# A change to a kernel

A Trainium2 kernel in raw Bass. Each change is traced through the code before it is run; then its result is given, and at the end why.

## The inputs

From the reference program:

~~~python
D_MODEL = 2048
BATCH = 1
SEQ = 256
DEPTH = 1
HEAD_DIM = 128
N_MIX_HEADS = D_MODEL // HEAD_DIM
A_HEADS = N_MIX_HEADS // 4
B_HEADS = (N_MIX_HEADS - A_HEADS) // 2
C_HEADS = N_MIX_HEADS - A_HEADS - B_HEADS
A_DK = HEAD_DIM
A_DV = HEAD_DIM
A_W = A_HEADS * A_DK
B_W = B_HEADS * HEAD_DIM
C_W = C_HEADS * HEAD_DIM
MIX_W = A_W + B_W + C_W
IN_SPLITS = [A_W, A_W, A_W, A_W, B_W, B_W, B_W, B_HEADS, C_W, C_W, C_W]
IN_COLS = sum(IN_SPLITS)
A_CHUNK = 64
B_Q_BLOCK = 128
C_BLOCK = 256
C_TOPK = 3
C_Q_BLOCK = 64
D_FF = 5632
CONV_W = 3
PLE_DIM = 256
EPS = 1e-6
TINY = 1e-30
NEG = -1e30
MIX_WIDTH = D_MODEL
BLOCK = 128
SWA_HEADS = 16
SWA_KV_HEADS = 2
SWA_HEAD_DIM = 64
SWA_GROUP = SWA_HEADS // SWA_KV_HEADS
WINDOW = 128
REL_BUCKETS = 32
REL_MAX_DIST = 128
MLA_HEADS = 8
MLA_Q_RANK = 384
MLA_KV_RANK = 128
MLA_NOPE_DIM = 128
MLA_ROPE_DIM = 64
MLA_V_DIM = 128
MLA_QK_DIM = MLA_NOPE_DIM + MLA_ROPE_DIM
ROPE_THETA = 10000.0
D_FF_2 = 4 * D_MODEL
OFF_SWA_Q = 0
def setup_inputs(seed=0):
    out = dict(first_inputs(seed))
    for name, value in second_inputs(seed + 1).items():
        if name != "x":
            out[name + "_2"] = value
    return out
def setup_inputs(seed=0):
    import zlib
    import numpy as np
    out = dict(_drawn_inputs(seed))
    spreads = {}
    factors = {'attn_norm': 3.946,
     'fox_bf': 4.395,
     'hgrn_onorm': 8.0,
     'fox_qnorm': 8.0,
     'fox_knorm': 8.0,
     'moba_qnorm': 8.0,
     'moba_knorm': 8.0,
     'ffn_norm': 4.233,
     'conv_b': 8.0,
     'ple_norm': 64.0,
     'b_mod_2': 5.096,
     'attn_norm_g_2': 8.0,
     'swa_sinks_2': 200.0,
     'rel_bias_2': 12.301,
     'mla_q_norm_g_2': 31.587,
     'mla_kv_norm_g_2': 38.469,
     'mlp_norm_g_2': 22.836,
     'final_norm_g_2': 21.845}
    for name, (base, spread) in spreads.items():
        noise = np.random.default_rng([zlib.crc32(name.encode()), seed]).standard_normal(out[name].shape)
        drawn = base * np.exp(spread * noise) if base else spread * noise
        out[name] = __import__('jax').numpy.asarray(drawn.astype(out[name].dtype))
    for name, factor in factors.items():
        out[name] = (out[name] * factor).astype(out[name].dtype)
    return out
~~~

## The kernel

This version passes the check below. Parts that the changes do not touch are left out, as marked.

~~~python
from contextlib import ExitStack
import numpy as np
import concourse.bass as bass
from concourse import mybir
F32 = mybir.dt.float32
F32R = mybir.dt.float32r
ACT = mybir.ActivationFunctionType
ALU = mybir.AluOpType
AX = mybir.AxisListType
P = 128
T = 256
DM = 2048
KB = DM // P
EPS = 1e-6
TINY = 1e-30
NEG = -1e30
HD = 128
A_H, B_H, C_H = 4, 6, 6
D_FF = 5632
D_FF2 = 8192
SWA_H, SWA_D, SWA_KV = 16, 64, 2
MLA_H, MLA_N, MLA_R = 8, 128, 64
MLA_QR, MLA_KVR = 384, 128
# ... lines 24 to 31 left out
U_A, U_B, U_C = 16, 19, 18
# ... lines 33 to 35 left out
U_IN2 = 15
# ... lines 37 to 39 left out
UNITS = U_A + U_B + U_C + 2 * U_OUT + U_FFN1 + U_PLEP + U_PLEG + U_IN2 + U_UQ + U_UKV + 2 * U_OUT + U_FFN2
RAW = 4
HS = 4
LOOK = 3
NMOD = 2 * 6 * KB
MOD_SLOTS = 2
COLS = {}
# ... lines 47 to 53 stand in the diff
def stages(*names):
    return {n: i + 1 for i, n in enumerate(names)}
class Counts:
    def __init__(self, eng, **start):
        self.eng, self.n, self.i, self.per = eng, dict(start), None, {}
    def val(self, name, value):
        step = self.per.get(name, 0)
        return value + self.i * step if step else value
    def loop(self, times, body, **per):
        before = dict(self.n)
# ... lines 64 to 85 left out
def build(nc, a):
    ctx = ExitStack()
    with ctx:
        base = [16512]
        def at(name, shape, off_kb, dt=F32):
            return nc.alloc_sbuf_tensor_at(name, shape, dt, offset=base[0] + int(off_kb * 1024))
# ... lines 92 to 108 left out
        sec = at("sec", [P, 37, T], 144)
# ... lines 110 to 114 left out
        S0, S1 = 0, 19
        ident = at("ident", [P, P], 181)
        ones = at("ones", [P, P], 181.5)
        dist = at("dist", [P, T], 182)
        causal = at("causal", [P, T], 183)
        par = at("par", [P, NPAR], 184)
# ... lines 121 to 123 left out
        small = at("small", [P, 64], 187.125)
        stat = lambda J, n: small[:, 8 * (J % 3) + 2 * n:8 * (J % 3) + 2 * n + 2]
        fqt = small[:, 24:24 + 2 * B_H]
        gsc = at("gsc", [P, 2], 187.375)
        T0 = 187.5
# ... lines 129 to 138 left out
        kq = at("kq", [P, A_H, T], T0 + 4)
        atd = at("atd", [P, 2, 512], T0 + 8)
        at01 = at("at01", [P, 512], T0 + 12)
        vtok = at("vtok", [P, 2, 512], T0 + 14)
        hmask = at("hmask", [P, 8, P], 128 + 8)
        prob = at("prob", [P, 3, 3 * P], T0)
        probT = at("probT", [P, 2, 3 * P], T0 + 4.5)
        vt = at("vt", [P, 2 * P], T0 + 9)
# ... lines 147 to 154 stand in the diff
        hsqh = at("hsqh", [P, 2, 512], T0 + 10, F32R)
        hrs = at("hrs", [P, T], T0 + 4)
        hpair = at("hpair", [P, T], T0 + 5, F32R)
        strip = at("strip", [P, 2 * B_H - 1 + P], T0 + 19, F32R)
        apair = at("apair", [P, T], T0 + 1, F32R)
        pick = at("pick", [P, 2 * B_H], T0 + 19.625, F32R)
# ... lines 161 to 189 left out
        PS = [ctx.enter_context(nc.psum_tensor(f"ps{i}", [P, 512], F32)) for i in range(8)]
# ... lines 191 to 194 left out
        s_round, s_split, s_used, s_evac = map(sem, ("hi_rounded", "lo_ready", "half_used", "block_taken"))
        s_modl = [sem(f"mod_loaded{i}") for i in range(MOD_SLOTS)]
        s_modu, s_mod = sem("mod_used"), sem("mod_ready")
        s_dch = sem("dve_chain")
# ... lines 199 to 207 left out
        s_pick, s_fT, s_fq = sem("selectors_ready"), sem("gate_sums_transposed"), sem("gate_sums_by_query")
# ... lines 209 to 214 left out
        s_hsq, s_hss, s_hrms, s_hr, s_hb, s_hn, s_qk = map(sem, (
# ... lines 216 to 220 left out
        s_vT, s_vt, s_fa, s_fv = map(sem, ("v_transposed", "v_tokens", "gate_act", "gate_dve"))
# ... lines 222 to 234 left out
        cols = lambda name: par[:, COLS[name][0]:COLS[name][0] + COLS[name][1]]
# ... lines 236 to 238 left out
        FIRST = {}
# ... lines 240 to 265 left out
            if kind == "quad":
                return [(2 * h + b, [(4 * b + k, k) for k in range(4)], True, True) for b in range(2)]
            raise ValueError(kind)
        NBLK = {"full": 1, "eight": 2, "quad": 4}
        XPAIR = [xs[:, k, :, :] for k in range(KB)]
        XFFN = XPAIR[0:8] + [xc[:, k, :, :] for k in range(8)]
# ... lines 272 to 281 stand in the diff
        SCALED["ffn2"] = SCALED["in2"] + U_IN2
        hpairs = lambda buf, n=CH: [buf[:, j, :, :] for j in range(n)]
        EARLY_SUMS = 2
        FIRST_BLOCKS, ENTRY_SUMS = 4, {5: (0, 1), 6: (2,), 7: (3,)}
        MOD_UNIT = 5
        JOB_LAG = 3
        LEVELS = LVL + [128]
        FOX_V, FOX_J, MOBA_N = 7, 13, 2 * U_C - 9
# ... lines 290 to 302 left out
        LATE_MODS = 18
# ... lines 304 to 307 left out
        swa_steps = lambda i: [s for s, at_half in enumerate(SWA_STEP) if at_half == i]
        mla_steps = lambda i: share(MLA_H + JOB_LAG, i, MLA_J, 2 * U_OUT - 1)
        out_taken = lambda steps, i: [j - JOB_LAG for j in steps(i) if j >= JOB_LAG]
        qt = lambda t: slice(t * P, (t + 1) * P)
        into = lambda j: strip[:, 2 * B_H - 1 - j:2 * B_H - 1 - j + P]
        spread = lambda j: pick[:, j:j + 1].to_broadcast([P, P])
        low_rows = lambda n: slice(32, 32 + n)
        acc_cols = lambda t, first, n: acc[t][first // 1024][:, first % 1024:first % 1024 + n]
# ... lines 316 to 327 stand in the diff
                                          (spread(h), fkey[:, 0:keys(t)])],
                        bias=causal, scale=1.0, slope=None, sink=None, row=lambda t: fqt[:, B_H * t + h:B_H * t + h + 1],
                        v=[vfox[:, q, h * P:(h + 1) * P] for q in range(2)], rows=slice(0, P), out=mix[:, A_H + h, :])
        def moba_job(h):
            return dict(scores=lambda t: [(sec[:, S1 + h, qt(t)], sec[:, S1 + C_H + h, 0:keys(t)])],
                        bias=dist, scale=None, slope=SLOPES[h], sink=None,
                        v=[vmoba[:, q, h * P:(h + 1) * P] for q in range(2)], rows=slice(0, P), out=mix[:, A_H + B_H + h, :])
# ... lines 335 to 363 left out
        def _(sp):
            def load_x(g):
                sp.dma_start(x[:, 4 * g:4 * g + 4, :], a["x"][:, 4 * g:4 * g + 4, :]).then_inc(s_x[g], 16)
            sp.dma_start(par[:, :], a["par"]).then_inc(s_par, 16)
# ... lines 368 to 380 left out
            rounds, rest = divmod(UNITS - RAW, RAW)
# ... lines 382 to 398 left out
        def _(pool):
# ... lines 400 to 424 left out
            pool.wait_ge(s_used, 2 * FIRST["in2"][0])
# ... lines 426 to 438 left out
            pool.wait_ge(s_used, 2 * (FIRST["ffn2"][0] + 2 * CH))
            pool.dma_start(finrow[:, :], row(a["fin"])).then_inc(s_finr, 16)
        @block.tensor
        def _(pe):
            c, low_next = Counts(pe, h=0, b=0, hp=0), [False]
            def high_run(kind, src, half, hh, b, opens):
                hi = wh[:, hh % HS, :]
# ... lines 446 to 476 left out
            def unit(kind, src, xwait=None, between=None, joined=False, split=False, paired=False, turn=True):
# ... lines 478 to 481 left out
                for half in range(2):
# ... lines 483 to 486 left out
                    hi, lo = wh[:, hh % HS, :], wl[:, hh % HS, :]
                    for bi, tiles, first, last in gemm_blocks(kind, half):
# ... lines 489 to 491 left out
                        for n, (t, k) in enumerate(tiles):
                            if xwait is not None and (half == 0 or kind == "full"):
# ... lines 494 to 511 left out
                        if not joined and not split:
                            pe.wait_ge(s_split, c.val("h", hh + 1))
                            for n, (t, k) in enumerate(tiles):
                                m = nc.tensor.matmul(out[:, 0:T], lo[:, t * P:(t + 1) * P], src[k][:, 0, :], start=False,
                                                     stop=last and n == len(tiles) - 1, skip_group_check=True)
                    m.then_inc(s_used, 1)
                    c.n["h"] += 1
# ... lines 519 to 525 stand in the diff
                    pe.wait_ge(s_split, hh + 1)
# ... lines 527 to 539 stand in the diff
                    m.then_inc(s_used, 1)
                    c.n["h"] += 1
                if e == of - 1:
                    c.n["b"] += TOK_BANKS[width]
            def square_sums(n, i=0):
                pe.wait_ge(s_sqs, SUMS(n) + i + 1)
                nc.tensor.matmul(PS[4][:, 0:T], ones[:, :], summed_to(n, i), start=i == 0, stop=i == (0 if n else 3)).then_inc(s_ssq, 1)
            def head_norm(m, i):
# ... lines 548 to 556 left out
                if 6 <= i < 9:
                    pe.wait_ge(s_hr, m + 1)
                    for j in (2 * i - 12, 2 * i - 11):
                        if j >= 4:
                            pe.wait_ge(s_hn, 6 * m + j - 3)
# ... lines 562 to 594 left out
            def level(lv):
                pe.wait_ge(s_hv, HV[f"kq{lv}"] if lv else HV["silu_q"])
                for t in range(2 if lv < 128 else 1):
                    for h in range(A_H):
                        ks = (kq if lv else kk)[:, h, qt(t)]
# ... lines 600 to 602 left out
            def hgrn(i):
# ... lines 604 to 612 left out
                if i == H_END + 1:
                    pe.wait_ge(s_ha, HA["at01"])
                    pe.wait_ge(s_evac, FIRST["B"][1])
# ... lines 616 to 633 left out
            def first_blocks():
                for h in range(2 * FIRST_BLOCKS):
# ... lines 636 to 638 left out
                    hi, lo = wh[:, h % HS, :], wl[:, h % HS, :]
# ... lines 640 to 642 left out
                    for g in range(2):
                        low = []
                        for k in range(4 * g, 4 * g + 4):
# ... lines 646 to 648 left out
                            last = q == 1 and k == 7
# ... lines 650 to 670 left out
            def projection(u, between):
                if u in TOK:
                    token_unit(u, between)
                else:
                    unit("full", XPAIR, between=between, split=u in SPLIT_COLS)
            for u in range(FIRST_BLOCKS, U_A + U_B):
# ... lines 677 to 691 stand in the diff
                projection(U_A + U_B + u, lambda q: fox(2 * u + q))
            def moba(i):
                for j in moba_steps(i):
                    if j == JOB_LAG:
                        pe.wait_ge(s_evac, FIRST["out"][1])
                    if j == 0:
                        pe.wait_ge(s_hn, 12)
# ... lines 699 to 705 left out
            def down(buf, between=lambda i: None, last=False):
                c.n["hp"] += CH
                pe.wait_ge(s_h, c.n["hp"])
                for g in range(4):
# ... lines 710 to 713 left out
                    for i, (e, ts) in enumerate([(e, (t,)) for t in range(2) for e in range(4)] if apart else
# ... lines 715 to 719 left out
                        for n in range(2):
                            k = 2 * e + n
                            hi, lo = (w[:, hh % HS, 512 * n:512 * (n + 1)] for w in (wh, wl))
# ... lines 723 to 741 left out
            def sums_back(m):
                pe.wait_ge(s_evac, FIRST["ffn1"][1] + 2 * CH * NC1 + CH * (NC1 - 1) + CH_LAST + 2 * (m // 2 + 1))
# ... lines 744 to 766 left out
            for _ in range(2 * U_PLEP):
                hh, b = c.n["h"], c.n["b"]
                pe.wait_ge(s_split, hh + 1)
                for q in range(2):
                    pe.wait_ge(s_evac, b + q - 3)
                    for r in range(2):
                        out = PS[(b + q) % 4][:, r * T:(r + 1) * T]
                        for k in range(2):
                            w = slice((4 * q + 2 * r + k) * P, (4 * q + 2 * r + k + 1) * P)
                            hi, lo = wh[:, hh % HS, w], wl[:, hh % HS, w]
# ... lines 777 to 795 left out
            def swa(i):
                if i == 4:
                    square_sums(N_ATTN2)
                if i == VT_AT:
                    pe.wait_ge(s_rr, 1)
                    pe.wait_ge(s_evac, FIRST["in2"][1] + SWA_V + 1)
# ... lines 802 to 804 left out
                if i == LAT + 1:
# ... lines 806 to 810 left out
                    nc.tensor.matmul(PS[7][:, T:2 * T], ones[:, :], hsq4[:, 3, :], start=True, stop=True).then_inc(s_hss, 1)
# ... lines 812 to 823 left out
            for n in range(2 * (U_UQ + U_UKV)):
# ... lines 825 to 845 left out
                for q in range(nb):
                    pe.wait_ge(s_evac, b + q - 3)
                    if n in VALUE_HALF:
                        out, xh, xl = PS[(b + q) % 4], src[0][:, 0, qt(q)], src[0][:, 1, qt(q)]
                        hi, lo = wh[:, hh % HS, 0:512], wl[:, hh % HS, 0:512]
# ... lines 851 to 854 left out
                    for r in range(2):
                        out = PS[(b + q) % 4][:, r * T:(r + 1) * T]
                        for k, pair in enumerate(src):
                            t = (2 * q + r) * len(src) + k
                            hi, lo = wh[:, hh % HS, t * P:(t + 1) * P], wl[:, hh % HS, t * P:(t + 1) * P]
# ... lines 860 to 884 left out
        def _(act):
# ... lines 886 to 914 left out
            def half_copy(tmps):
                u = c.n["u"]
                c.n["u"] += 1
                if u in TOK:
                    width, e, of = TOK[u][2:]
# ... lines 920 to 956 left out
            def root(n):
                act.wait_ge(s_ssq, SUMS(n + 1))
                nc.scalar.activation(RSTD[n][:, 0:T], PS[4][:, 0:T], ACT.Sqrt, scale=1.0 / DM, bias=col("eps")).then_inc(s_rms, 1)
# ... lines 960 to 972 left out
            def his(phase, dsts, srcs):
                act.wait_ge(s_used, 2 * FIRST[phase][0])
                for d, s in zip(dsts, srcs):
                    nc.scalar.activation(d[:, 0, :], s, ACT.Copy).then_inc(s_yh, 1)
            def add_bias(phase, j, dst, fn=ACT.Identity):
                act.wait_ge(s_scl, SCALED[phase] + j + 1)
                nc.scalar.activation(dst, tb[:, j % 2, 0:T], fn, bias=tb[:, j % 2, T:T + 1]).then_inc(s_evac, 1)
            def head_norm(m, s0, i):
# ... lines 981 to 987 left out
                if i == 4:
                    act.wait_ge(s_hss, 6 * m + 6)
                    nc.scalar.activation(hrs[:, :], PS[6][:, 0:T], ACT.Sqrt, scale=1.0 / HD, bias=col("eps")).then_inc(s_hrms, 1)
            def job_step(j0, make, n, j):
                if 0 <= j - 3 < n:
                    d, J = make(j - 3), j0 + j - 3
                    act.wait_ge(s_pv, J + 1)
                    nc.scalar.activation(d["out"], PS[7][d["rows"], 0:T], ACT.Copy).then_inc(s_oe, 1)
                if 0 <= j - 2 < n:
# ... lines 997 to 1000 left out
                    nc.scalar.activation(probT[:, J % 2, :], PS[6][:, 0:3 * P], ACT.Copy).then_inc(s_pt, 1)
# ... lines 1002 to 1022 left out
            def entry(i):
# ... lines 1024 to 1027 left out
                if i == 2:
                    act.wait_ge(s_c, 16)
                    nc.scalar.activation(cexp[:, :], crow[:, :], ACT.Exp, scale=-1.0).then_inc(s_cact, 1)
# ... lines 1031 to 1035 left out
            def hgrn(i):
                k, r = divmod(i - H_LV, H_STEP)
                if i == H_EXP:
                    act.wait_ge(s_scl, A_H)
                    nc.scalar.activation(kq[:, :, :], f4, ACT.Exp, scale=-1.0).then_inc(s_ha, 1)
                    act.wait_ge(s_hv, HV["lb_d"])
                    nc.scalar.activation(small[:, 20:24], small[:, 16:20], ACT.Exp).then_inc(s_ha, 1)
                if i == H_LN:
                    act.wait_ge(s_hv, HV["ln_in"])
                    nc.scalar.activation(f4, f4, ACT.Ln)
                    nc.scalar.activation(kq[:, :, :], kq[:, :, :], ACT.Ln, scale=1.0 / LN_SPLIT).then_inc(s_ha, 1)
                if i == H_SIGQ:
                    act.wait_ge(s_hv, HV["w_free_q"])
                    act.wait_ge(s_scl, 2 * A_H)
                    nc.scalar.activation(kq[:, :, :], q4, ACT.Sigmoid).then_inc(s_ha, 1)
                if i == H_GATE:
                    act.wait_ge(s_scl, SCALED["B"])
                    nc.scalar.activation(gsig[:, :, :], g4, ACT.Sigmoid).then_inc(s_ha, 1)
                if r == 1 and 0 <= k < len(LEVELS):
                    act.wait_ge(s_hv, HV[f"dec{LEVELS[k]}"])
                    nc.scalar.activation(kq[:, :, :], kq[:, :, :], ACT.Exp).then_inc(s_ha, 1)
                if i == H_END:
                    act.wait_ge(s_hp, HP["lvl128"])
                    nc.scalar.activation(at01[:, :], PS[4][:, :], ACT.Copy).then_inc(s_ha, 1)
# ... lines 1060 to 1065 left out
                if i == H_END + 2:
                    act.wait_ge(s_hp, HP["var"])
                    nc.scalar.activation(kk[:, 0, :], PS[4][:, 0:T], ACT.Sqrt, scale=1.0 / HD, bias=col("eps")).then_inc(s_ha, 1)
# ... lines 1069 to 1074 left out
            for u in range(FIRST_BLOCKS, U_A):
                step(between=lambda q: hgrn(2 * u + q), first=low_half_a)
            for u in range(U_A, U_A + U_B):
                step(between=lambda q: hgrn(2 * u + q), first=low_half_a)
            def fox(i):
                if i == 0:
                    act.wait_ge(s_hv, HV["done"])
# ... lines 1082 to 1101 stand in the diff
                    act.wait_ge(s_scl, SCALED["C"] + 2 * C_H)
                head_norm(1, S1, i - MOBA_N)
                if 0 <= i - MIX_AT < 4:
                    his("C", XMIX["out"][2 * (i - MIX_AT):], [mix[:, 2 * (i - MIX_AT) + k, :] for k in range(2)])
            for u in range(U_C):
                step(between=lambda q: fox(2 * u + q), first=low_half_a)
            def moba(i):
# ... lines 1109 to 1149 left out
            def h_hi(buf, j):
                c.n["y"] += 1
                act.wait_ge(s_hy, c.val("y", c.n["y"]))
                nc.scalar.activation(buf[:, j, 0, :], yf[:, (c.n["y"] - 1) % 2, :], ACT.Copy).then_inc(s_hh, 1)
# ... lines 1154 to 1168 left out
            def hi_p():
                act.wait_ge(s_p, 16)
                for k in range(2):
                    nc.scalar.activation(XP[k][:, 0, :], pin[:, k, :], ACT.Copy).then_inc(s_yh, 1)
# ... lines 1173 to 1187 left out
            def proj_take(n):
                act.wait_ge(s_used, c.n["h"])
                act.wait_ge(s_evac, FIRST["plep"][1] + 2 * n)
                for q in range(2):
                    nc.scalar.activation(mix[:, 4 * n + 2 * q:4 * n + 2 * q + 2, :].rearrange("p a t -> p (a t)"),
                                         PS[(FIRST["plep"][1] + 2 * n + q) % 4][:, :], ACT.Copy).then_inc(s_evac, 1)
# ... lines 1194 to 1212 left out
            def sigmoid(j):
                act.wait_ge(s_scl, SCALED["pleg"] + j + 1)
                nc.scalar.activation(yf[:, j % 2, :], yf[:, j % 2, :], ACT.Sigmoid).then_inc(s_ps, 1)
            c.n["b"] = FIRST["pleg"][1]
            def shifted(j):
                if j == 1:
                    act.wait_ge(s_used, 2 * FIRST["pleg"][0])
# ... lines 1220 to 1245 left out
            def swa(i):
# ... lines 1247 to 1249 left out
                if i == LAT + 1:
                    act.wait_ge(s_hss, 14)
                    for k in range(2):
                        nc.scalar.activation(hvr[:, k, :], PS[7][:, k * T:(k + 1) * T], ACT.Sqrt,
                                             scale=1.0 / (MLA_QR, MLA_KVR)[k], bias=col("eps")).then_inc(s_hrms, 1)
# ... lines 1255 to 1293 left out
            def relu2(n):
# ... lines 1295 to 1298 left out
                act.wait_ge(s_evac, FIRST["ffn2"][1] + n + 1)
# ... lines 1300 to 1305 left out
            def x_by_token(i):
                if i < 8:
                    g, t = divmod(i, 2)
                    act.wait_ge(s_xT, i + 1)
                    nc.scalar.activation(xt[:, t, 512 * g:512 * (g + 1)], PS[4 + i % 4][:, :], ACT.Copy).then_inc(s_xtok, 1)
# ... lines 1311 to 1327 left out
            for t in range(2):
# ... lines 1329 to 1334 left out
                for q in range(2):
                    b = y[:, t, 512 * q:512 * (q + 1)]
                    nc.scalar.activation(b, b, ACT.Copy, scale=rcol[:, t:t + 1]).then_inc(s_fina, 1)
# ... lines 1338 to 1344 left out
        def _(dve):
            c = Counts(dve, h=0, b=0, c=0, m=0, g=0, y=0, l=0, t=0, k=0, a=0)
            def link(*ins):
                for i in ins:
                    i.then_inc(s_dch, 1)
                c.n["c"] += len(ins)
                dve.wait_ge(s_dch, c.val("c", c.n["c"]))
            def sub(h):
                if h < 2 * UNITS:
                    dve.wait_ge(s_round, c.val("h", h + 1))
                    if h // 2 in SPLIT_COLS:
# ... lines 1356 to 1358 left out
                        nc.vector.tensor_tensor(high, full[:, :, o:e], high.bitcast(F32), ALU.subtract).then_inc(s_split, 1)
                        return
                    nc.vector.tensor_tensor(wl[:, h % HS, :], raw[:, (h // 2) % RAW, (h % 2) * 1024:(h % 2 + 1) * 1024],
                                            wh[:, h % HS, :].bitcast(F32), ALU.subtract).then_inc(s_split, 1)
            def half(before=None, after=None, pre=None):
# ... lines 1364 to 1375 left out
            def bank():
                c.n["b"] += 1
                return PS[(c.n["b"] - 1) % 4]
# ... lines 1379 to 1381 left out
            def take_scaled(dst, tmps, by):
# ... lines 1383 to 1385 left out
                nc.vector.tensor_tensor(tmp, bank()[:, 0:T], tmp, ALU.add).then_inc(s_evac, 1)
                dve.wait_ge(s_evac, c.val("b", c.n["b"]))
                nc.vector.tensor_tensor(dst, tmp, by[:, 0:T], ALU.mult).then_inc(s_scl, 1)
                c.n["a"] += 1
                c.n["t"] += 1
            def take_tokens(u):
                tile, at_col, width, e, of = TOK[u]
                if e < of - 1:
                    return
# ... lines 1395 to 1401 stand in the diff
                else:
                    ps = bank()
                    for t in range(2):
                        m = nc.vector.tensor_scalar(tile[:, t, at_col:at_col + T], ps[:, t * T:(t + 1) * T],
                                                    rtok[:, t:t + 1], None, ALU.mult)
                    m.then_inc(s_evac, 1)
            def sum_halves(tmps):
# ... lines 1409 to 1411 left out
                nc.vector.tensor_tensor(tmp, bank()[:, 0:T], tmp, ALU.add).then_inc(s_evac, 1)
                c.n["a"] += 1
            def scale_sum(dst, tmps, by):
                n = c.n["t"]
                dve.wait_ge(s_evac, n + 1)
                nc.vector.tensor_tensor(dst, tmps[:, n % tmps.shape[1], :], by[:, 0:T], ALU.mult).then_inc(s_scl, 1)
# ... lines 1418 to 1421 left out
            def add_joined(ks):
                for k in ks:
                    nc.vector.tensor_tensor(x[:, k, :], bank()[:, 0:T], x[:, k, :], ALU.add).then_inc(s_evac, 1)
# ... lines 1425 to 1440 left out
            def mods(n):
                for j in range(n):
                    m = c.n["m"]
                    dve.wait_ge(s_modl[m % 2], 16 * (m // 2 + 1))
                    nc.vector.tensor_tensor_reduce(out=modraw[:, m % 2, :], in0=modraw[:, m % 2, :],
                                                   in1=cb[:, (m % 2) * 1024:(m % 2 + 1) * 1024],
                                                   scale=1.0, scalar=0.0, op0=ALU.mult, op1=ALU.add,
# ... lines 1448 to 1473 left out
            def lo_x(name, ks):
                for k in ks:
                    dve.wait_ge(s_yh, XS[name] + k + 1)
                    b = XOF[name][k]
                    nc.vector.scalar_tensor_tensor(b[:, 1, 0:T], x[:, k, :], GAIN[name][:, k:k + 1],
                                                   b[:, 0, 0:T].bitcast(F32), ALU.mult, ALU.subtract).then_inc(s_xs, 1)
            def shift_lo(n, shift):
                dve.wait_ge(s_sh, 2 * n + 1)
                nc.vector.tensor_tensor(xd[:, :, 1, T:T + 2], shift.unsqueeze(2).to_broadcast([P, KB, 2]),
                                        xd[:, :, 0, T:T + 2].bitcast(F32), ALU.subtract).then_inc(s_sh, 1)
            def take_rstd(phase, j, by):
                if j >= 2:
                    dve.wait_ge(s_evac, FIRST[phase][1] + j - 1)
                nc.vector.tensor_tensor(tb[:, j % 2, :], bank()[:, 0:T + 2], by[:, :], ALU.mult).then_inc(s_scl, 1)
            def lo(ready, pair, src, shift=None):
                dve.wait_ge(s_yh, ready + 1)
                hi = pair[:, 0, :].bitcast(F32)
# ... lines 1491 to 1495 left out
            def square_adds(n, g):
                pair, other = sq[:, g % 2, 0:2, :], sq[:, 1 - g % 2, 0:2, :]
                dve.wait_ge(s_sq, 4 * n + g + 1)
                nc.vector.tensor_tensor(pair, pair, sq[:, g % 2, 2:4, :], ALU.add).then_inc(s_sqh, 1)
                dve.wait_ge(s_sqh, 4 * n + g + 1)
                if n and g:
                    nc.vector.tensor_tensor(pair, pair, other, ALU.add).then_inc(s_sqr, 1)
                    dve.wait_ge(s_sqr, MERGES(n) + g)
                if not n or g == 3:
                    if n:
                        dve.wait_ge(s_ssq, max(4, SUMS(n - 1)))
                    nc.vector.tensor_tensor(summed_to(n, g), pair[:, 0, :], pair[:, 1, :], ALU.add).then_inc(s_sqs, 1)
# ... lines 1508 to 1520 left out
            def head_norm(m, s0, gq, gk, i):
                if 0 <= i < 3:
                    for j in (2 * i, 2 * i + 1):
                        dve.wait_ge(s_hsq, 6 * m + j + 1)
                        nc.vector.tensor_tensor(hsql[:, j % 2, :], hsq[:, j % 2, :], hsqh[:, j % 2, :].bitcast(F32),
                                                ALU.subtract).then_inc(s_hlow, 1)
# ... lines 1527 to 1550 left out
                            m = nc.vector.scalar_tensor_tensor(prob[:, J % 3, part(t)], s, d["scale"], b, ALU.mult, ALU.add)
# ... lines 1552 to 1560 left out
                        m = nc.vector.tensor_scalar(stat(J, 0), stat(J, 3), d["sink"], -1.0, ALU.max, ALU.mult)
# ... lines 1562 to 1603 left out
            def decays(k):
# ... lines 1605 to 1613 left out
                nc.vector.tensor_tensor(left(kq[:, :, :], lv), end, left(b, lv), ALU.subtract).then_inc(s_hv, 1)
                mask = hmask[:, 0 if prev == 0 else 1 + LVL.index(prev), :].unsqueeze(1).to_broadcast([P, A_H, P])
                for t in range(2):
                    ps = PS[4 + t][:, :].rearrange("p (h s) -> p h s", h=A_H)
# ... lines 1618 to 1628 left out
            def hgrn(i):
                k, r = divmod(i - H_LV, H_STEP)
                if i == H_ROOT + 1:
                    dve.wait_ge(s_rspread, 1)
                    nc.vector.tensor_copy(rtok, PS[5][:, 0:2]).then_inc(s_rtok, 1)
                if i == H_EXP:
                    nc.vector.tensor_tensor(lbd, cols("lb"), cols("lb"), ALU.subtract).then_inc(s_hv, 1)
# ... lines 1636 to 1653 left out
                if i == H_SCAN:
                    dve.wait_ge(s_ha, HA["ln"])
                    nc.vector.tensor_tensor(f4, f4, kq[:, :, :], ALU.add).then_inc(s_hv, 1)
# ... lines 1657 to 1669 left out
                if i == H_PICK:
# ... lines 1671 to 1674 left out
                    for o in (0, 32):
                        rows = slice(o, o + 2 * B_H)
                        nc.vector.tensor_copy(pick[rows, :], ident[rows, rows])
                        nc.vector.tensor_copy(strip[:, 2 * B_H - 1 + o:2 * B_H + o], ones[:, 0:1]).then_inc(s_pick, 1)
# ... lines 1679 to 1717 left out
            fulls(U_A, keep_first, between=lambda i: (entry(i), hgrn(i)), late=3)
            def first_mod(i):
                if i == 2 * MOD_UNIT:
                    dve.wait_ge(s_cb, 16)
            taken_b, taken_c = keep(S0, U_A), keep(S1, U_A + U_B)
            fulls(U_B, lambda j: taken_b(j, j), lambda j: j >= MOD_UNIT, lambda i: (hgrn(2 * U_A + i), first_mod(i)))
# ... lines 1724 to 1748 stand in the diff
                    for k in (2 * (i - MIX_AT) - 2, 2 * (i - MIX_AT) - 1):
                        lo(XS["mix"] + k, XMIX["out"][k], mix[:, k, :])
            def fox_jobs(i):
                for j in fox_steps(i):
                    if j == 0:
                        dve.wait_ge(s_fq, 1)
# ... lines 1755 to 1772 left out
            def conv(j):
# ... lines 1774 to 1777 left out
                nc.vector.scalar_tensor_tensor(cv[:, q, :], hg[:, q, 0:T], w(0), cv[:, q, :], ALU.mult, ALU.add).then_inc(s_conv, 1)
# ... lines 1779 to 1790 left out
            def h_lo(buf, j):
                l = c.n["l"]
                dve.wait_ge(s_hh, c.val("l", l + 1))
                nc.vector.tensor_tensor(buf[:, j, 1, :], yf[:, l % 2, :], buf[:, j, 0, :].bitcast(F32),
                                        ALU.subtract).then_inc(s_h, 1)
# ... lines 1796 to 1841 left out
            def sums_to_x(m):
                dve.wait_ge(s_accT, m + 1)
                b = x[:, 2 * m:2 * m + 2, :].rearrange("p a t -> p (a t)")
                nc.vector.tensor_tensor(b, PS[4 + m % 4][:, :], b, ALU.add).then_inc(s_accx, 1)
# ... lines 1846 to 1864 left out
            dve.wait_ge(s_evac, FIRST["down1"][1])
# ... lines 1866 to 1884 left out
                i = nc.vector.tensor_tensor(m, m, cols("bmod")[:, n0 * KB:n1 * KB], ALU.add)
# ... lines 1886 to 1894 left out
            rest = NMOD - LATE_MODS - c.n["m"]
# ... lines 1896 to 2033 left out
            def sum_step(chunk, g, t):
# ... lines 2035 to 2039 left out
                nc.vector.tensor_tensor(gated[:, n % 2, :], bank()[:, :], g2row[:, cols_g], ALU.mult).then_inc(s_evac, 1)
                dve.wait_ge(s_evac, c.n["b"])
                nc.vector.tensor_tensor(xt[:, t, cols_g], xt[:, t, cols_g], gated[:, n % 2, :], ALU.add).then_inc(s_xa, 1)
# ... lines 2043 to 2056 left out
            def final(i):
# ... lines 2058 to 2060 left out
                if i == 2 * CH - 2:
                    dve.wait_ge(s_lsq, 6)
                    link(nc.vector.tensor_reduce(pre, ssq.rearrange("p (t g) -> p t g", g=4)[:, :, 0:3], AX.X, ALU.add))
                    nc.vector.tensor_scalar(pre, pre, 1.0 / DM, col("eps"), ALU.mult, ALU.add).then_inc(s_pre, 1)
# ... lines 2065 to 2084 left out
def kernel(**inputs):
# ... lines 2086 to 2091 left out
    def tiles(m):
        k, n = m.shape
        return m.reshape(k // P, P, n // P, P).transpose(2, 1, 0, 3)
    w = np.zeros((UNITS, P, 2, 8, P), f32)
    at = [0]
    def put(t, per_half):
        b, _, k, _ = t.shape
        if per_half == 0:
            w[at[0]:at[0] + b] = t.reshape(b, P, 2, 8, P)
            at[0] += b
        else:
            t = t.reshape(b // (2 * per_half), 2, per_half, P, k, P).transpose(0, 3, 1, 2, 4, 5)
            n = t.shape[0]
            w[at[0]:at[0] + n, :, :, 0:per_half * k] = t.reshape(n, P, 2, per_half * k, P)
            at[0] += n
    def put_rows(t):
        t = t.transpose(2, 1, 0, 3)
        for first, nb in ((0, 4), (4, t.shape[2] - 4)):
            if nb:
                ks = 8 // nb
                part = t[:, :, first:first + nb, :].reshape(nb, 2, ks, P, nb * P).transpose(0, 3, 1, 2, 4)
                w[at[0]:at[0] + nb] = part.reshape(nb, P, 2, 8, P)
                at[0] += nb
    def put_by_rows(t):
        t = t.transpose(2, 1, 0, 3)
        for first in range(0, t.shape[2], 4):
# ... lines 2118 to 2121 left out
    def row_halves_apart(n):
        t = w[0:n].transpose(2, 0, 1, 3, 4).copy()
        w[0:n] = t.reshape(n, 2, P, 8, P).transpose(0, 2, 1, 3, 4)
    w_in = i["w_in"][0]
    a_w, b_w, c_w = A_H * HD, B_H * HD, C_H * HD
    o = 4 * a_w + 3 * b_w
    put(tiles(w_in[:, a_w:2 * a_w]), 0)
    row_halves_apart(A_H)
# ... lines 2130 to 2139 stand in the diff
        put(tiles(i["w_out"][0])[:, :, k:k + KB // 2, :], 1)
    gate, up, down = (i[k][0] for k in ("w_gate", "w_up", "w_down"))
    n = CH * P
    for c in range(NC1 + 1):
        put(tiles(gate[:, c * n:(c + 1) * n]), 0)
        if c:
            put_by_rows(tiles(down[(c - 1) * n:c * n, :]))
# ... lines 2147 to 2163 left out
    first = at[0] - U_UQ - U_UKV
# ... lines 2165 to 2178 left out
    par = np.zeros((P, NPAR), f32)
    def param(name, v):
        o, k = COLS[name]
        par[:, o:o + k] = v.reshape(k, P).T
    for name, key in (("attn", "attn_norm"), ("ffn", "ffn_norm"), ("ple", "ple_norm"), ("attn2", "attn_norm_g_2"),
                      ("mlp2", "mlp_norm_g_2"), ("fq", "fox_qnorm"), ("fk", "fox_knorm"),
# ... lines 2185 to 2191 stand in the diff
    par[:, COLS["conv"][0]:] = taps.transpose(2, 1, 0).reshape(P, -1)
    p_, j_ = np.arange(P)[:, None], np.arange(T)[None, :]
    seen = j_ <= P + p_
    dist = np.where(seen, -(P + p_ - j_), -1e33).astype(f32)
    causal = np.where(seen, 0.0, NEG).astype(f32)
    s_, t_ = np.arange(P)[:, None], np.arange(P)[None, :]
    hmask = np.stack([s_ == t_] + [(s_ // (2 * m) == t_ // (2 * m)) & (s_ // m % 2 == 0) & (t_ // m % 2 == 1)
# ... lines 2199 to 2206 left out
    half = MLA_R // 2
# ... lines 2208 to 2233 left out
~~~

## The check

Each version is built for the chip and then run in the instruction-level simulator with its race detector on. The run must end, and the outputs must be finite and agree with the reference within bounds. A version can fail by a data race, a semaphore race, a deadlock, NaN or inf, wrong values, a read of memory that it has not written, or a refusal by the build. The simulator fills memory that was never written with NaN and refuses most reads of bytes that still belong to an earlier tile.

## Change 1, to the kernel above

~~~diff
--- before.py
+++ after.py
@@ -47,7 +47,7 @@
 _n = 0
 for _name, _k in (("attn", 16), ("ffn", 16), ("ple", 16), ("attn2", 16), ("mlp2", 16),
                   ("fq", 1), ("fk", 1), ("mq", 1), ("mk", 1), ("onorm", 1), ("lb", 4),
-                  ("qn", 3), ("kvn", 1), ("bf", 1), ("sink", 16), ("eps", 1), ("bmod", 96), ("conv", 4 * (D_FF // P))):
+                  ("qn", 3), ("kvn", 1), ("bf", 6), ("sink", 16), ("eps", 1), ("bmod", 96), ("conv", 4 * (D_FF // P))):
     COLS[_name] = (_n, _k)
     _n += _k
 NPAR = _n
@@ -147,8 +147,10 @@
         vfox = at("vfox", [P, 2, B_H * HD], 144 + 2 * B_H)
         vmoba = at("vmoba", [P, 2, C_H * HD], 144 + 19 + 2 * C_H)
         rtok = small[:, 40:42]
-        gtmp = at("gtmp", [B_H, T], T0 + 17)
-        fsum = at("fsum", [B_H, T], T0 + 17)
+        upper = at("upper", [P, T], T0 + 17)
+        glog = at("glog", [P, 2, P], T0 + 15)
+        gz = small[:, 42:42 + 2 * B_H]
+        gexp = at("gexp", [P, 2 * B_H], 187.4375)
         fkey = at("fkey", [P, T], T0 + 18, F32R)
         hsq = at("hsq", [P, 2, 512], T0)
         hsql = at("hsql", [P, 2, 512], T0 + 6, F32R)
@@ -272,10 +274,10 @@
         XP = [px[:, k, :, :] for k in range(2)]
         XD = [xd[:, k, :, :] for k in range(KB)]
         XOF = {"attn": XPAIR, "ffn": XFFN, "ple": XPAIR, "attn2": XD, "mlp2": XD}
-        SPLIT_COLS = {U_A + U_B - 1: (32, 64), FIRST["in2"][0] + U_IN2 - 1: (64, P)}
+        SPLIT_COLS = {FIRST["in2"][0] + U_IN2 - 1: (64, P)}
         XLAT = [xlat[:, k, :, :] for k in range(4)]
         XMIX = {"out": [xm[:, k, :, :] for k in range(KB // 2)] + XPAIR[8:16], "out2": XPAIR[8:16] + XPAIR[0:8]}
-        SCALED = {"B": 3 * A_H, "C": 3 * A_H + 2 * B_H + 1}
+        SCALED = {"B": 3 * A_H, "C": 3 * A_H + 2 * B_H}
         SCALED["out"] = SCALED["C"] + 2 * C_H
         SCALED["pleg"] = SCALED["out"] + 2 * (D_FF // P)
         SCALED["in2"] = SCALED["pleg"] + U_PLEG
@@ -316,12 +318,16 @@
         part = lambda t: slice(P * t, P * (2 * t + 1))
         keys = lambda t: P * (t + 1)
         TOK = {}
+        GATED = T + B_H
         for first, n, tile in ((8, A_H, vtok), (U_A + 2 * B_H, B_H, vfox), (U_A + U_B + 2 * C_H, C_H, vmoba)):
             for k in range(4):
                 TOK[first + k] = (tile, 0, 512, k, 4)
-            for k in range(n - 4):
-                TOK[first + 4 + k] = (tile, 512, T, k, 2)
-        TOK_BANKS = {512: 2, T: 1}
+            width, of = (GATED, 3) if tile is vfox else (T, 2)
+            for k in range(of if n > 4 else 0):
+                TOK[first + 4 + k] = (tile, 512, width, k, of)
+        TOK_BANKS = {512: 2, GATED: 2, T: 1}
+        rows_of = lambda width, n: range(*((0, 3, 6, 9, 12, 14, 16)[n:n + 2] if width == GATED else
+                                           (1024 // width * n, 1024 // width * (n + 1))))
         assert all(n in (4, 6) for n in (A_H, B_H, C_H))
         def fox_job(h):
             return dict(scores=lambda t: [(sec[:, S0 + h, qt(t)], sec[:, S0 + B_H + h, 0:keys(t)]),
@@ -519,7 +525,6 @@
                 c.n["b"] += NBLK[kind]
             def token_unit(u, between):
                 tile, at_col, width, e, of = TOK[u]
-                ks = 1024 // width
                 for half in range(2):
                     between(half)
                     hh, b = c.n["h"], c.n["b"]
@@ -527,13 +532,12 @@
                     if e == half == 0:
                         for q in range(TOK_BANKS[width]):
                             pe.wait_ge(s_evac, b + q - 3)
-                    for n in range(ks):
-                        k = ks * (2 * e + half) + n
+                    for n, k in enumerate(rows_of(width, 2 * e + half)):
                         xh, xl = XPAIR[k][:, 0, :], XPAIR[k][:, 1, :]
                         hi, lo = (w[:, hh % HS, n * width:(n + 1) * width] for w in (wh, wl))
                         for t in range(2):
-                            out = PS[(b + t) % 4][:, :] if width == 512 else PS[b % 4][:, t * T:(t + 1) * T]
-                            opens = k == 0 and (width == 512 or t == 0)
+                            out = PS[b % 4][:, t * T:(t + 1) * T] if width == T else PS[(b + t) % 4][:, 0:width]
+                            opens = k == 0 and (width > T or t == 0)
                             nc.tensor.matmul(out, xh[:, qt(t)], hi, start=opens, stop=False, skip_group_check=True)
                             nc.tensor.matmul(out, xh[:, qt(t)], lo, start=False, stop=False, skip_group_check=True)
                             m = nc.tensor.matmul(out, xl[:, qt(t)], hi, start=False, stop=k == KB - 1, skip_group_check=True)
@@ -677,15 +681,20 @@
                 projection(u, lambda q: hgrn(2 * u + q))
             def fox(i):
                 head_norm(0, i - 1)
+                if i == FOX_J - 1:
+                    pe.wait_ge(s_hn, 6)
+                    pe.wait_ge(s_fv, 2)
+                    tri, rest = upper[:, 0:P], upper[:, P:T]
+                    nc.tensor.matmul(PS[7][:, T:2 * T], glog[:, 0, :], upper[:, :], start=True, stop=False)
+                    nc.tensor.matmul(PS[7][:, T + P:2 * T], glog[:, 1, :], tri, start=False, stop=True)
+                    nc.tensor.matmul(PS[7][:, 0:B_H], tri, glog[:, 0, 0:B_H], start=True, stop=True)
+                    nc.tensor.matmul(PS[7][:, B_H:2 * B_H], rest, glog[:, 0, 0:B_H], start=True, stop=False)
+                    nc.tensor.matmul(PS[7][:, B_H:2 * B_H], tri, glog[:, 1, 0:B_H], start=False, stop=True).then_inc(s_fT, 1)
                 for j in fox_steps(i):
                     if j == JOB_LAG:
                         pe.wait_ge(s_evac, FIRST["C"][1] - 1)
                     if j == 0:
-                        pe.wait_ge(s_hn, 6)
                         pe.wait_ge(s_qk, 1)
-                        for t in range(2):
-                            m = nc.tensor.transpose(PS[7][:, B_H * t:B_H * (t + 1)], fsum[:, qt(t)], ident[0:B_H, 0:B_H])
-                        m.then_inc(s_fT, 1)
                     job_step(J_FOX, fox_job, B_H, j)
                 head_norm(1, i - MOBA_N)
             for u in range(U_C):
@@ -1082,20 +1091,18 @@
                     act.wait_ge(s_scl, SCALED["C"])
                 if i != 1:
                     head_norm(0, S0, max(i - 1, 0))
-                if i == FOX_V - 1:
-                    nc.scalar.activation(gtmp[:, :], sec[32:32 + B_H, S0 + 18, :], ACT.Copy).then_inc(s_fa, 1)
-                if i == FOX_V + 1:
+                if i == FOX_V:
+                    act.wait_ge(s_evac, FIRST["C"][1])
+                    nc.scalar.activation(gexp[:, :], gz, ACT.Abs).then_inc(s_fa, 1)
+                    act.wait_ge(s_fa, 1)
+                    nc.scalar.activation(gexp[:, :], gexp[:, :], ACT.Exp, scale=-1.0).then_inc(s_fa, 1)
+                if i == FOX_V + 2:
                     act.wait_ge(s_fv, 1)
-                    nc.scalar.activation(gtmp[:, :], sec[0:B_H, S0 + 18, :], ACT.Abs).then_inc(s_fa, 1)
-                    act.wait_ge(s_fa, 2)
-                    nc.scalar.activation(gtmp[:, :], gtmp[:, :], ACT.Exp, scale=-1.0).then_inc(s_fa, 1)
-                if i == FOX_V + 3:
-                    act.wait_ge(s_fv, 2)
-                    nc.scalar.activation(gtmp[:, :], gtmp[:, :], ACT.Ln).then_inc(s_fa, 1)
+                    nc.scalar.activation(gexp[:, :], gexp[:, :], ACT.Ln).then_inc(s_fa, 1)
+                if i == FOX_J - 1:
+                    act.wait_ge(s_fT, 1)
+                    nc.scalar.activation(fqt, PS[7][:, 0:2 * B_H], ACT.Copy).then_inc(s_fq, 1)
                 for j in fox_steps(i):
-                    if j == 0:
-                        act.wait_ge(s_fT, 1)
-                        nc.scalar.activation(fqt, PS[7][:, 0:2 * B_H], ACT.Copy).then_inc(s_fq, 1)
                     job_step(J_FOX, fox_job, B_H, j)
                 if i == MOBA_N:
                     act.wait_ge(s_oe, J_MOBA)
@@ -1395,7 +1402,13 @@
                 if tile is vtok:
                     dve.wait_ge(s_rtok, 1)
                     dve.wait_ge(s_cw, 16)
-                if width == 512:
+                if width == GATED:
+                    for t in range(2):
+                        ps = bank()
+                        nc.vector.tensor_scalar(tile[:, t, at_col:at_col + T], ps[:, 0:T], rtok[:, t:t + 1], None, ALU.mult)
+                        nc.vector.scalar_tensor_tensor(gz[:, B_H * t:B_H * (t + 1)], ps[:, T:GATED], rtok[:, t:t + 1], cols("bf"),
+                                                       ALU.mult, ALU.add).then_inc(s_evac, 1)
+                elif width == 512:
                     for t in range(2):
                         nc.vector.tensor_scalar(tile[:, t, 0:512], bank()[:, :], rtok[:, t:t + 1], None, ALU.mult
                                                 ).then_inc(s_evac, 1)
@@ -1724,25 +1737,26 @@
             dve.wait_ge(s_const, 48)
             link(nc.vector.tensor_scalar(gsc[:, 0:1], cols("fq"), HD ** -0.5, None, ALU.mult),
                  nc.vector.tensor_scalar(gsc[:, 1:2], cols("mq"), HD ** -0.5, None, ALU.mult))
-            z = sec[0:B_H, S0 + 18, :]
             def fox(i):
                 head_norm(0, S0, gsc[:, 0:1], cols("fk"), i - 1)
-                if i == FOX_V:
-                    dve.wait_ge(s_fa, 1)
-                    nc.vector.scalar_tensor_tensor(z, z, cols("bf")[0:B_H, :], gtmp[:, :], ALU.add, ALU.add).then_inc(s_fv, 1)
-                if i == FOX_V + 2:
+                if i == FOX_V - 1:
+                    link(nc.vector.memset(glog[:, :, :], 0.0), nc.vector.memset(upper[:, P:T], 1.0),
+                         nc.vector.tensor_scalar(upper[:, 0:P], causal[:, P:T], 0.0, None, ALU.is_lt))
+                    link(nc.vector.tensor_tensor(upper[:, 0:P], upper[:, 0:P], ident[:, :], ALU.add))
+                if i == FOX_V + 1:
+                    dve.wait_ge(s_fa, 2)
+                    link(nc.vector.tensor_scalar(gz, gz, 0.0, None, ALU.min))
+                    nc.vector.tensor_scalar(gexp[:, :], gexp[:, :], 1.0, None, ALU.add).then_inc(s_fv, 1)
+                if i == FOX_V + 3:
                     dve.wait_ge(s_fa, 3)
-                    link(nc.vector.tensor_scalar(z, z, 0.0, None, ALU.min))
-                    nc.vector.tensor_scalar(gtmp[:, :], gtmp[:, :], 1.0, None, ALU.add).then_inc(s_fv, 1)
-                if i == FOX_V + 4:
-                    dve.wait_ge(s_fa, 4)
-                    link(nc.vector.tensor_tensor(z, z, gtmp[:, :], ALU.subtract))
-                    link(nc.vector.tensor_tensor_scan(fsum[:, qt(0)], ones[0:B_H, :], z[:, qt(0)], 0.0, ALU.mult, ALU.add))
-                    link(nc.vector.tensor_tensor_scan(fsum[:, qt(1)], ones[0:B_H, :], z[:, qt(1)], fsum[:, P - 1:P],
-                                                      ALU.mult, ALU.add))
-                    hi = fkey[0:B_H, :]
-                    link(nc.vector.tensor_scalar(hi, fsum[:, :], -1.0, None, ALU.mult))
-                    nc.vector.scalar_tensor_tensor(fkey[low_rows(B_H), :], fsum[:, :], -1.0, hi.bitcast(F32),
+                    nc.vector.tensor_tensor(glog[:, :, 0:B_H], gz.rearrange("p (t h) -> p t h", h=B_H),
+                                            gexp[:, :].rearrange("p (t h) -> p t h", h=B_H), ALU.subtract).then_inc(s_fv, 1)
+                if i == FOX_J - 1:
+                    dve.wait_ge(s_fT, 1)
+                    dve.wait_ge(s_fq, 1)
+                    hi, sums = fkey[0:B_H, :], PS[7][0:B_H, T:2 * T]
+                    link(nc.vector.tensor_scalar(hi, sums, -1.0, None, ALU.mult))
+                    nc.vector.scalar_tensor_tensor(fkey[low_rows(B_H), :], sums, -1.0, hi.bitcast(F32),
                                                    ALU.mult, ALU.subtract).then_inc(s_qk, 1)
                 head_norm(1, S1, gsc[:, 1:2], cols("mk"), i - MOBA_N)
                 if 0 < i - MIX_AT <= 4:
@@ -2130,10 +2144,13 @@
     put(tiles(w_in[:, 0:a_w]), 0)
     put_rows(tiles(w_in[:, 2 * a_w:3 * a_w]))
     put(tiles(w_in[:, 3 * a_w:o - b_w]), 0)
-    put_rows(tiles(w_in[:, o - b_w:o]))
-    gate_cols = np.zeros((DM, P), f32)
-    gate_cols[:, 0:B_H] = gate_cols[:, 32:32 + B_H] = w_in[:, o:o + B_H]
-    put(tiles(gate_cols), 0)
+    v_w = w_in[:, o - b_w:o + B_H]
+    put_rows(tiles(v_w[:, 0:4 * HD]))
+    last = v_w[:, 4 * HD:].reshape(KB, P, 2 * HD + B_H)
+    for n, (k0, k1) in enumerate(((0, 3), (3, 6), (6, 9), (9, 12), (12, 14), (14, 16))):
+        rows = last[k0:k1].transpose(1, 0, 2).reshape(P, -1)
+        w[at[0] + n // 2, :, n % 2].reshape(P, 8 * P)[:, 0:rows.shape[1]] = rows
+    at[0] += 3
     put(tiles(w_in[:, o + B_H:o + B_H + 2 * c_w]), 0)
     put_rows(tiles(w_in[:, o + B_H + 2 * c_w:o + B_H + 3 * c_w]))
     for k in (0, KB // 2):
@@ -2185,7 +2202,7 @@
                       ("mq", "moba_qnorm"), ("mk", "moba_knorm"), ("onorm", "hgrn_onorm"), ("lb", "lb_logits"),
                       ("qn", "mla_q_norm_g_2"), ("kvn", "mla_kv_norm_g_2"), ("bmod", "b_mod_2")):
         param(name, i[key])
-    par[0:B_H, COLS["bf"][0]] = i["fox_bf"][0]
+    par[:, COLS["bf"][0]:COLS["bf"][0] + B_H] = i["fox_bf"][0]
     par[:, COLS["eps"][0]] = EPS
     par[:, COLS["sink"][0]:COLS["sink"][0] + SWA_H] = i["swa_sinks_2"].reshape(-1)[order]
     taps = np.concatenate([i["conv_w"][0], i["conv_b"]], axis=0).reshape(4, -1, P)
~~~

### Trace

1. Hunks in order.
 - `COLS["bf"]` goes from 1 to 6 columns.
 - `gtmp`/`fsum` go; `upper` (T0+17), `glog` (T0+15), `gz` (small 42:54) and `gexp` (187.4375) arrive.
 - `SPLIT_COLS` loses the gate unit; `SCALED["C"]` drops by 1.
 - `TOK` gives vfox 4+3 units, the last three 262 wide; `rows_of` replaces `ks`.
 - PE `token_unit` and PE `fox` get new shapes and PS[7] matmuls.
 - ACT `fox` works on `gexp`/`gz`.
 - DVE `take_tokens` gets a GATED branch; DVE `fox` loses its scan.
 - The host packs weights and `bf` anew.

2. Unit and bank counts. B had 12 full units, 6 value units and 1 gate, 19 in all. Now it has 12+4+3 = 19. Keys of `TOK` run 28..34 and C starts at 35. Banks before: 12+2+1+1 = 16; now 12+2+2 = 16. `s_evac` gets two increments in the GATED branch, where T gave one and the gate one. `FIRST["C"][1]` therefore keeps its value. `s_scl` loses the gate's increment: 12+12 = 24, as `SCALED["C"]` now says. A and C entries: n=4 gives none extra, n=6 gives 2.

3. `rows_of(262, n)`: n=0 gives 0..2, n=3 gives 9..11, n=4 gives 12,13, n=5 slices `[5:7]` and gives 14,15. All 16 rows are covered once. Three rows take 786 columns of the 1024 in a half. For 512, n gives 2n and 2n+1; for 256, 4n..4n+3, the same as the old `ks` formula. The host puts `last[k0:k1]` as (P, rows*262) into unit n//2, half n%2, in the same order. `v_w[:, 512:]` is 256+6 columns, with the gate directly after V in `IN_SPLITS`. The reshape of `w[a, :, b]` has contiguous inner 8*P, so it is a view and the assignment reaches `w`.

4. PE in a GATED unit: output is `PS[(b+t)%4][:, 0:262]`, 1048 bytes, in one bank each. `opens` holds at k=0 for both t, needed because there are two banks. The bank waits cover q=0,1. `c.n["b"] += 2` falls on e=2. DVE calls `bank()` twice, which matches.

5. DVE GATED: `scalar_tensor_tensor` has one PSUM tensor, `cols("bf")` in SBUF and a [P,1] scalar. z = gate*rstd + bf, with tokens on partitions, and the host fills bf on all 128 rows. The increment sits on the later of two in-order DVE instructions. ACT waits `s_evac >= FIRST["C"][1]`, so gz is complete before Abs.

6. Gate chain. ACT i=7: Abs (s_fa 1), self-wait, Exp (2). DVE i=8: waits 2, min on gz linked, gexp+1 (s_fv 1). ACT i=9: waits 1, Ln (s_fa 3). DVE i=10: waits 3, glog = min(z,0) - ln(1+exp(-|z|)) (s_fv 2). This is the log sigmoid. Each in-place overwrite follows its last reader. Glog columns 6..127 were zeroed and linked at i=6, so no unwritten byte goes into the 128-wide stationary operand.

7. `upper`: causal's second half is NEG where j' > p, so `is_lt 0` gives 1 there, and adding ident gives s <= t. The link covers each step before the final s_fv increment. Its address lies inside old vtok (T0+14..18). Can hgrn still read that? The former fsum lived in those bytes too, and ACT's entry into fox waits for `HV["done"]`; DVE itself produced that in order, after taking the last hgrn results. Other tenants of T0+15 would be among left-out lines.

8. PE matmuls at i=12. First: PS[7][:, 256:512] = glog0^T @ upper, prefix sums then the total of tile 0. Second: adds glog1^T @ tri onto 384:512, bits set, no start. Third: start on 0:6 clears the bank's bits, but group one is finished and data stays, as the Trainium skill's PSUM page states. Fourth and fifth: rest@glog0 starts, tri@glog1 adds; nothing starts between them. fqt column 6t+h matches `fox_job`. The question left is the group check: the first says `stop=False` on 256 columns and the second stops 128 of them without `skip_group_check`. The Trainium skill states no such region rule; the chip's bits give the right numbers.

9. PS[7] ordering. Head_norm's readers: PE waits s_hn 6. ACT copies fqt after s_fT. DVE waits s_fT and also s_fq, so ACT and DVE do not read bank 7 together. PE's first job waits s_qk 1, incremented by DVE's last read, so the next PE write is behind both. No collision remains.

10. Is there a cycle at i=12? PE needs s_fv 2 (DVE i=10) and s_hn 6; PE's use at arguments 6..8 is i=7..9, and DVE calls head_norm before its wait. ACT needs PE i=12, DVE needs ACT i=12, PE i=14 needs DVE i=12. Each edge points to an earlier place. No cycle shows.

11. fkey: hi = -sums from PSUM rows 0:6, low = -sums-hi into rows 32:38. One PSUM input each, with a link between them. Head sums sit on partitions 0..5 because glog's column is the output partition. The selectors are unchanged.

12. Space. gexp: 48 bytes from 187.4375 end at 187.484, below T0 = 187.5; gsc ends at 187.383. Gz ends at column 54 of 64 and starts at rtok's end, 42. Par: columns were 383, now 388, 1552 bytes from 184, ending 16 bytes above 185.5 KB. The tenants between there and 187.125 are left out; one starting at exactly 185.5 would overlap the last conv taps. Nothing printed shows this.

13. Weighing. No printed line yields a certain fault. The remaining risks are the par growth and the group check over unequal regions. The riskiest new access is DVE's read of PS[7] beside ACT's, and it is closed by `dve.wait_ge(s_fq, 1)` with s_qk guarding PE. The forecast is a pass.

Verdict before the run: it passes the check (chance of passing: 72 in 100).

### Result

The version passed the check.

## Why change 1 passed

A near version failed with a data race:

~~~text
PsumBankConflict: PSUM bank conflict (core 0): DVE READ(ps7) and the earlier Activation READ(ps7) both use PSUM bank 7, partitions 0-31, and nothing orders them: the earlier instruction is Activation instruction #175 and engine DVE is only synchronized with Activation instructions through #174.
Prior Instruction I-15244 : ACT Activation wait:S[gate_sums_transposed]>=1 out=[dt.float32@small_78_set+24:[[64, 128], [1, 12]]] in=[dt.float32@ps7_set:[[512, 128], [1, 12]], 0, 1, 0] func=ActivationFunctionType.Copy  update:S[gate_sums_by_query]++1
[cut]
~~~

From that version to this one:

~~~diff
--- before.py
+++ after.py
@@ -1754,4 +1754,5 @@
                 if i == FOX_J - 1:
                     dve.wait_ge(s_fT, 1)
+                    dve.wait_ge(s_fq, 1)
                     hi, sums = fkey[0:B_H, :], PS[7][0:B_H, T:2 * T]
                     link(nc.vector.tensor_scalar(hi, sums, -1.0, None, ALU.mult))
~~~

The easiest place to break is bank 7 at `i == FOX_J - 1`. PE's last gate matmul increments `s_fT`, which releases two readers. ACT copies `PS[7][:, 0:2 * B_H]` into `fqt` and increments `s_fq`, while DVE reads `PS[7][0:B_H, T:2 * T]`. The columns differ, but the bank and partitions 0-31 are the same.

`dve.wait_ge(s_fq, 1)` holds DVE until ACT's copy has completed. PE's first job then waits `s_qk` 1, which is incremented by DVE's second and last read of `sums`.

The near version lacks only that wait. Its message names Activation #175, a Copy reading 12 columns of ps7, which waits on `gate_sums_transposed` and updates `gate_sums_by_query`; DVE was synchronized only through #174. The part of the message shown prints no DVE instruction. It is likely the `tensor_scalar` that writes `hi`, the first read of `sums`.

The rule is in the message, and the Trainium skill's PSUM page agrees: two engines on one bank and quadrant collide, reads against reads included. The near version was not run on a chip.

The trace in hindsight. Step 9 decided it: it names the ACT and DVE reads of bank 7 and the `s_fq` wait that parts them.

Step 7 is false where it says "The former fsum lived in those bytes too". `fsum` was `[B_H, T]`, 6 partitions, while `upper` covers 128, and `glog` at T0+15 had no such predecessor. Step 7's order against hgrn's readers of `vtok` rests on left-out lines. So do the `s_hn` count in steps 9 and 10, and the tenants after `par` in step 12.

The pass settles, for the checker, the open doubts about the group check over unequal regions, the 16 bytes of `par` above 185.5, and the reuse of `vtok`'s bytes.

To carry over. When a change lets one PE increment release both an ACT and a DVE read of the same PSUM bank and quadrant, look for a semaphore that orders the two reads, even where their columns are disjoint.
